# A change to a kernel

A Trainium2 kernel in Tile. Each change is traced through the code before it is run; then its result is given, and at the end why.

## The inputs

From the reference program:

~~~python
D_MODEL = 1024
BATCH = 1
SEQ = 1024
DEPTH = 1
DEC_BATCH = 8
DEC_SEQ = 4
PAST_LEN = 8192
PAGE_SIZE = 128
N_META = 16
D_MIX = 2 * D_MODEL
D_CONV_GRP = D_MODEL
D_SSM = D_MIX - D_CONV_GRP
SSM_HEAD_DIM = 64
SSM_HEADS = D_SSM // SSM_HEAD_DIM
SSM_GROUPS = 2
SSM_STATE = 128
SSM_CONV = 4
CHUNK = 128
CONF_KERNEL = 31
FFN_KERNEL = 3
D_FF = 2816
GN = SSM_GROUPS * SSM_STATE
XBC_DIM = D_SSM + 2 * GN
OFF_Z = 2 * D_CONV_GRP
OFF_XBC = OFF_Z + D_SSM
OFF_DT = OFF_XBC + XBC_DIM
IN_PROJ_DIM = OFF_DT + SSM_HEADS
EPS = 1e-5
kernel_name = "hymba_conformer_ssd_convffn_step"
_first_inputs = setup_inputs
_narrow_inputs = setup_inputs
~~~

The reference program's inputs, by name, type and shape:

~~~text
x_prompt: float32 [1, 1024, 1024]
x_sample: float32 [8, 4, 1024]
state_conf_conv: float32 [1, 8, 30, 1024]
state_xbc_conv: float32 [1, 8, 3, 1536]
state_ssm: float32 [1, 8, 16, 64, 128]
state_ffn_conv: float32 [1, 8, 2, 5632]
meta_tokens: float32 [16, 1024]
norm_mix_g: float32 [1, 1024]
w_in: float32 [1, 1024, 4624]
conf_conv_w: float32 [1, 31, 1024]
conf_conv_b: float32 [1, 1024]
conf_ln_g: float32 [1, 1024]
conf_ln_b: float32 [1, 1024]
ssm_conv_w: float32 [1, 4, 1536]
ssm_conv_b: float32 [1, 1536]
dt_bias: float32 [1, 16]
a_log: float32 [1, 16]
d_skip: float32 [1, 16]
ssm_norm_g: float32 [1, 1024]
w_out: float32 [1, 2048, 1024]
norm_ffn_g: float32 [1, 1024]
w_up: float32 [1, 1024, 5632]
ffn_conv_w: float32 [1, 3, 5632]
ffn_conv_b: float32 [1, 5632]
w_down: float32 [1, 2816, 1024]
norm_final_g: float32 [1024]
~~~

## The kernel

This version passes the check below. Parts that the changes do not touch are left out, as marked.

~~~python
from contextlib import ExitStack, contextmanager
import concourse.bass as bass
import concourse.tile as tile
from concourse import mybir
from concourse._compat import with_exitstack
F = mybir.dt.float32
R = mybir.dt.float32r
AF = mybir.ActivationFunctionType
ALU = mybir.AluOpType
AX = mybir.AxisListType
PSUM = bass.MemoryType.PSUM
P = 128
D = 1024
T = 1072
NP = 1040
NS = 32
NB = 8
KD = 8
FF = 2816
KF = 22
CH = [(0, 358), (358, 358), (716, 356)]
TT = [(128 * j, 128) for j in range(8)] + [(1024, 48)]
EPS = 1e-5
# ... lines 24 to 30 stand in the diff
CG = [(0, 352), (352, 352), (704, 352)]
CHB = 3
XB = 6
HRB = 3
FZB = 1
CRB = 1
HNA0 = True
HNA1 = True
XDA0 = True
XDA1 = True
# ... lines 41 to 46 left out
XO = 2
CONV = 1_000_000
# ... lines 49 to 52 left out
ORDER = ("p0 p1 z1 z0 x10 p2 x8 x0 x2 p3 p4 x6 z2 p5 x3 dt x7 x1 z3 s0 s0 s0 p6 s0 s0 s0 p7 x5 x4 x11 x9 s0 q0 "
         "s0 r0 z4 z7 z6 z5 l l l l l s1 s1 s1 c0 s1 q1 s1 s0 c2 s1 c3 s1 s1 c4 s1 s0 c5 s1 c6 y0 y1 r1 c7")
@with_exitstack
def hybrid_kernel(ctx: ExitStack, tc: tile.TileContext, a: dict, outs: list):
    nc = tc.nc
    (o_yp, o_ys, o_pconf, o_pxbc, o_pssm, o_pffn, o_sconf, o_sxbc, o_sssm, o_sffn) = outs
    w_in, w_out, w_up, w_down = a["w_in"][0], a["w_out"][0], a["w_up"][0], a["w_down"][0]
    @contextmanager
    def prio(p):
        old = tc.cur_priority
        tc.cur_priority = p
        yield
        tc.cur_priority = old
    const = ctx.enter_context(tc.tile_pool(name="const", bufs=1))
    wp = ctx.enter_context(tc.tile_pool(name="wp", bufs=2))
    qa = ctx.enter_context(tc.tile_pool(name="qa", bufs=4))
    qb = ctx.enter_context(tc.tile_pool(name="qb", bufs=2))
    dram = ctx.enter_context(tc.tile_pool(name="dram", bufs=1, space=bass.MemoryType.DRAM))
    ps_mm = ctx.enter_context(tc.tile_pool(name="ps_mm", bufs=PMM, space=PSUM))
    ps_bk = ctx.enter_context(tc.tile_pool(name="ps_bk", bufs=PBK, space=PSUM))
    ps_sm = ctx.enter_context(tc.tile_pool(name="ps_sm", bufs=PSM, space=PSUM))
    h_d = dram.tile([D, T], F, name="h_d")
    ob_d = dram.tile([D, T], F, name="ob_d")
    h2_d = dram.tile([D, T], F, name="h2_d")
    g0_d = dram.tile([FF, 528], F, name="g0_d")
    g1_d = dram.tile([FF, 528], F, name="g1_d")
    x_d = dram.tile([1536, T], F, name="x_d")
    y_d = dram.tile([D, T], F, name="y_d")
    z_d = dram.tile([D, T], F, name="z_d")
    acs_d = dram.tile([160, P], F, name="acs_d")
    e_d = dram.tile([160, P], F, name="e_d")
    def fmv(d):
        return d.rearrange("(k p) t -> p k t", p=P)
    def quad(nm, dt, pool=None):
        return (pool or qa).tile([P, 4, T], dt, tag="Q", name=nm)
    def chunk_tile(nm):
        return chp.tile([P, 358], F, tag="ch", name=nm)
    def bank(nm):
        return ps_bk.tile([P, 512], F, tag="bk", name=nm)
    def mm_bank(nm):
        return ps_mm.tile([P, 512], F, tag="mm", name=nm)
    def small(nm):
        return ps_sm.tile([P, 512], F, tag="sm", name=nm)
    def eo(t):
        return t.rearrange("p (m two) -> p two m", two=2)
# ... lines 98 to 117 left out
    nc.gpsimd.memset(bones[:NS, :NS], 1.0)
    b4 = bones[:NS, :NS].rearrange("p (b t) -> p b t", t=4)
# ... lines 120 to 125 left out
    bsel = const.tile([3 * NS, NB], F, name="bsel")
    for r in range(3):
        nc.gpsimd.tensor_copy(bsel[NS * r:NS * r + NS], bones[:NS, 0:NS:4])
    mhalf = const.tile([P, 1], F, name="mhalf")
    nc.gpsimd.memset(mhalf, -0.5)
    def rsqrt(dst, src, n, w=1):
        nc.vector.tensor_scalar(dst, src, EPS, None, op0=ALU.add)
        nc.gpsimd.tensor_tensor(dst, dst, mhalf[:n].to_broadcast([n, w]), op=ALU.pow)
    i16 = const.tile([32, NH], F, name="i16")
    nc.gpsimd.tensor_tensor(i16, ident[:32, 0:16], ident[:32, 16:32], op=ALU.add)
# ... lines 136 to 139 left out
    dsrc = a["d_skip"][0].rearrange("(j two) -> two j", two=2)
# ... lines 141 to 147 left out
    def chain(ins):
        ins = ins.ins
        if ins.engine in last:
            tc.add_manual_dep(ins, last[ins.engine].name,
                              mybir.DependencyInfo(mybir.DependencyClass.NoSync, mybir.DependencyReason.DATA),
                              reason="order of the start")
        last[ins.engine] = ins
# ... lines 155 to 165 left out
    def load_w(src, kk):
# ... lines 167 to 169 left out
        with prio(URGENT):
# ... lines 171 to 173 left out
    def products(w, kk, mh, ml, ci, chained=False, order=None, tick=None, ch=CH):
        hi, lo = w
        c0, n = ch[ci]
        ps = mm_bank("mm")
        for j, k in enumerate(order or range(kk)):
# ... lines 179 to 196 left out
    sc, sx, sd = ExitStack(), ExitStack(), ExitStack()
    chp = sc.enter_context(tc.tile_pool(name="chp", bufs=CHB))
    pc = sc.enter_context(tc.tile_pool(name="pc", bufs=1))
    uh, ul = qk(u_hi), qk(u_lo)
    def gate(sgs):
        def ev(ci, c0, n, ps):
            sg = chunk_tile("sg")
            with prio(URGENT):
# ... lines 205 to 207 left out
    def glu(i, sgs, gs):
        gb = planes(i)
        def ev(ci, c0, n, ps):
            sg = sgs[ci]
            with prio(URGENT):
                n0 = min(n, NP - c0)
                nc.vector.scalar_tensor_tensor(gb[:, :, 15 + c0 // 2:15 + (c0 + n0) // 2], eo(sg[:, :n0]), 1.0,
                                               eo(ps[:, :n0]), op0=ALU.add, op1=ALU.mult)
                if n0 < n:
                    nc.vector.scalar_tensor_tensor(
                        gs[:, :, 30:34], sg[:, n0:n].rearrange("p (b t) -> p b t", t=4), 1.0,
                        ps[:, n0:n].rearrange("p (b t) -> p b t", t=4), op0=ALU.add, op1=ALU.mult)
        return ev
    def planes(i):
        return gq[i // 4][:, i % 4, :].rearrange("p (two m) -> p two m", two=2)
    with ExitStack() as s0:
        with tc.using_default_side("right"):
            p0 = s0.enter_context(tc.tile_pool(name="p0", bufs=1))
# ... lines 226 to 240 left out
        uf = flat[0][:, T:T + KD * 384].rearrange("p (k t) -> p k t", k=KD)
# ... lines 242 to 248 left out
        rt = [p0.tile([P, 3], F, name=f"rt{g}") for g in range(3)]
        prs = {}
        def square(j):
            n, g = TT[j][1], j // 3
            if j % 3 == 0:
                nc.gpsimd.memset(rt[g], 1.0)
            chain(nc.scalar.activation(junk[:n], xts[j][:n], AF.Square, scale=1.0 / 32,
                                       accum_out=rt[g][:n, j % 3:j % 3 + 1]))
        def turn(j):
            (c0, n), g = TT[j], j // 3
            o = c0 - GR[g][0]
            for q in range(2):
                px = bank("px")
# ... lines 262 to 265 left out
        def rstd(g):
            chain(nc.vector.tensor_scalar(rt[g], rt[g], EPS, None, op0=ALU.add))
            nc.gpsimd.tensor_tensor(rt[g], rt[g], mhalf.to_broadcast([P, 3]), op=ALU.pow)
        def spread(g):
            chain(nc.vector.tensor_tensor(dg, ident.unsqueeze(1).to_broadcast([P, 3, P]),
                                          rt[g].unsqueeze(2).to_broadcast([P, 3, P]), op=ALU.mult))
            prs[g] = small("pr")
            chain(nc.tensor.matmul(prs[g][:, 0:3 * P], ones, dg.rearrange("p a b -> p (a b)"), start=True, stop=True))
        def two(g, i):
# ... lines 275 to 282 left out
        def high(g, i):
            u, hi, lo = two(g, i)
            chain(nc.scalar.copy(hi, u))
        def low(g, i):
            u, hi, lo = two(g, i)
# ... lines 288 to 296 left out
        def load_vectors():
            nc.sync.dma_start(rv[0:31, :], a["conf_conv_w"][0])
            for i, nm in enumerate(("conf_conv_b", "conf_ln_g", "conf_ln_b", "ssm_norm_g", "norm_ffn_g")):
                nc.sync.dma_start(rv[31 + i:32 + i, :], a[nm])
            for h, rx in enumerate(rxs):
# ... lines 302 to 305 left out
        def conv_vectors():
# ... lines 307 to 312 left out
            chain(nc.vector.tensor_tensor(fsum[:, :, 0:15], confv[:, :, 0:30:2], confv[:, :, 1:31:2], op=ALU.add))
# ... lines 314 to 329 left out
        def pair0(ci, i):
            c0, n = CH[ci]
            if i == 0:
                pss[:] = [mm_bank("mm") for _ in range(2)]
# ... lines 334 to 342 left out
        def group(g, between):
# ... lines 344 to 357 left out
            nc.gpsimd.dma_start(fmv(h_d)[:, :, c0:c0 + n], xT[g][:, :, :n])
# ... lines 359 to 375 left out
    with tc.using_default_side("right"):
        px_ = sx.enter_context(tc.tile_pool(name="pxb", bufs=2))
    def in_tile(col, evac):
        gemm(load_w(w_in[:, col:col + P], KD), KD, uh, ul, evac)
    class Rows:
# ... lines 381 to 387 left out
            return self.ex[:, k - self.w:k]
        def flush(self, force=False):
            n = len(self.todo) * self.w
            if not (len(self.todo) == self.cap or force and n):
                return
            with prio(URGENT):
                pe = small("pe")
                nc.tensor.transpose(pe[:n, 0:P], self.ex[:, 0:n], ident)
                er = self.fixed[1] if self.fixed else self.pool.tile([P, P], F, tag="er", name="er", bufs=1)
# ... lines 397 to 407 stand in the diff
            in_tile(D + i * P, gate(sgs))
        gb = planes(i)
        gs = pc.tile([P, NB, 34], F, tag="gs", name="gs", bufs=2) if i else gs0
        st = pc.tile([120, 2, P], F, tag="st", name="st", bufs=2)
        src = a["state_conf_conv"][0].rearrange("b r c -> (b r) c")[:, i * P:(i + 1) * P]
        nc.sync.dma_start(st, src.rearrange("(h r) c -> r h c", h=2))
        pst = small("pst")
        for h in range(2):
            nc.tensor.transpose(pst[:, 120 * h:120 * h + 120], st[:, h, :], ident[:120, :120])
# ... lines 417 to 423 stand in the diff
        with prio(URGENT):
            nc.scalar.activation(eo(ex[:, 0:30]), gb[:, :, 520:535], AF.Copy, scale=0.5)
            nc.scalar.activation(ex[:, 30:62].rearrange("p (b t) -> p b t", t=4), gs[:, :, 30:34], AF.Copy, scale=0.5)
        conf_rows.flush()
        with prio(URGENT + 1):
            cs = pc.tile([P, NS], F, tag="cs", name="cs", bufs=2)
            for h in range(2):
                pr = pc.tile([P, NS // 2, CW], F, tag="pr", name="pr", bufs=1)
                win = bass.AP(tensor=gs.tensor, offset=gs.offset + 136 * h, ap=[gs.ap[0], [34, 4], [1, 4], [1, CW]])
# ... lines 433 to 435 left out
                nc.vector.tensor_reduce(cs[:, 16 * h:16 * h + 16], pr, axis=AX.X, op=ALU.add)
        HP = NP // 2
        with prio(CVP if CVP is not None else tc.cur_priority):
            E, O = gb[:, 0, :], gb[:, 1, :]
            z = pc.tile([P, 536], F, tag="fz", name="fz", bufs=FZB)
            nc.vector.tensor_tensor(z[:, 0:535], O[:, 0:535], E[:, 1:536], op=ALU.add)
# ... lines 442 to 448 left out
            for j in range(1, 16):
                nc.vector.scalar_tensor_tensor(pe_[:, 0:HP + (j < 15)], E[:, j:j + HP + (j < 15)], wv(2 * j),
                                               pe_[:, 0:HP + (j < 15)], op0=ALU.mult, op1=ALU.add)
            for j in range(1, 15):
                nc.vector.scalar_tensor_tensor(po_, O[:, j:j + HP], wv(2 * j + 1), po_, op0=ALU.mult, op1=ALU.add)
            nc.scalar.activation(pz, z[:, 0:HP], AF.Identity, scale=sv(0), bias=sv(16))
            for j in range(1, 16):
                nc.vector.scalar_tensor_tensor(pz, z[:, j:j + HP], sv(j), pz, op0=ALU.mult, op1=ALU.add)
            cg = gq[i // 4][:, i % 4, :]
            ca = cg[:, 0:NP].rearrange("p (m two) -> p m two", two=2)
            nc.vector.tensor_tensor(ca[:, :, 0], pe_[:, 0:HP], po_, op=ALU.add)
            nc.vector.tensor_tensor(pz, pz, pe_[:, 1:HP + 1], op=ALU.subtract)
            nc.vector.tensor_tensor(ca[:, :, 1], pz, po_, op=ALU.subtract)
            nc.vector.tensor_scalar(cg[:, NP:T], cs, confv[:, i, 31:32], None, op0=ALU.add)
    def emit_xbc(j):
        fb = px_.tile([P, 1099], F, tag="fb", name="fb")
        fs = fb[:, 1043:1099].rearrange("p (b t) -> p b t", t=7)
        nc.gpsimd.memset(fb[:, 0:3], 0.0)
        nc.scalar.copy(fs[:, :, 0:3], xbcv[:, j, 0:24].rearrange("p (b r) -> p b r", r=3))
        def ev(ci, c0, n, ps):
            with prio(URGENT):
                n0 = min(n, NP - c0)
                nc.scalar.copy(fb[:, 3 + c0:3 + c0 + n0], ps[:, :n0])
# ... lines 472 to 476 left out
        with prio(URGENT):
            nc.scalar.copy(ex[:, 0:3], fb[:, 3 + 1037:3 + 1040])
            nc.scalar.copy(ex[:, 3:27].rearrange("p (b t) -> p b t", t=3), fs[:, :, 4:7])
        xbc_rows.flush()
        dst = px_.tile([P, 1096], F, tag="xo", name="xo", bufs=XO)
        ds = fb[:, 0:NS].rearrange("p (b t) -> p b t", t=4)
        with prio(XP):
            for k in range(4):
                w = xbcv[:, j, 24 + k:25 + k]
                if k == 0:
                    nc.scalar.activation(dst, fb[:, k:k + 1096], AF.Identity, scale=w, bias=xbcv[:, j, 28:29])
                else:
                    nc.vector.scalar_tensor_tensor(dst, fb[:, k:k + 1096], w, dst, op0=ALU.mult, op1=ALU.add)
# ... lines 490 to 497 stand in the diff
            with prio(URGENT):
# ... lines 499 to 505 stand in the diff
        wd = sp[0].tile([P, KD, 2 * NH], R, name="wdh")
        nc.scalar.copy(wd[:, :, 0:NH], raw)
        nc.vector.tensor_tensor(wd[:, :, NH:], raw, wd[:, :, 0:NH].bitcast(F), op=ALU.subtract)
        dp = sp[0].tile([32, T], F, name="dp")
        for c0, n in CH:
            ps = ps_mm.tile([P, 512], F, tag="mm", name="mm")
            for k in range(KD):
                nc.tensor.matmul(ps[:32, :n], wd[:, k, :], uh(k)[:, c0:c0 + n], start=(k == 0), stop=False)
                nc.tensor.matmul(ps[:32, :n], wd[:, k, :], ul(k)[:, c0:c0 + n], start=False, stop=(k == KD - 1))
# ... lines 515 to 517 left out
        grp = [(128 * c, 128) for c in range(8)] + [(1024, 16), (NP, NS)]
        for c, (c0, n) in enumerate(grp):
            nc.tensor.matmul(pdv[:n, c, :], dp[:, c0:c0 + n], i16, start=True, stop=True)
        q = lambda nm: sp[0].tile([P, 10, NH], F, name=nm)
        x, e, s, s2, pl = q("sx"), cdt, q("s1"), dss, acs
        nc.vector.memset(x, 0.0)
        for sl, n in ((slice(0, 8), 128), (slice(8, 9), 16), (slice(9, 10), NS)):
            w_ = sl.stop - sl.start
            nc.vector.tensor_tensor(x[:n, sl, :], pdv[:n, sl, :],
                                    dtb[:n].unsqueeze(1).to_broadcast([n, w_, NH]), op=ALU.add)
        nc.vector.scalar_tensor_tensor(e, x, -1.0, x, op0=ALU.mult, op1=ALU.min)
        nc.scalar.activation(e, e, AF.Exp)
        nc.vector.tensor_scalar(s, e, 2.0, None, op0=ALU.add)
# ... lines 531 to 535 left out
        for d in (13, 11, 9, 7, 5, 3):
            nc.vector.scalar_tensor_tensor(pl, pl, 1.0 / d, s2, op0=ALU.add, op1=ALU.mult)
        nc.vector.scalar_tensor_tensor(pl, pl, 1.0, s, op0=ALU.add, op1=ALU.mult)
        nc.vector.memset(dts, 0.0)
        for sl, n in ((slice(0, 8), 128), (slice(8, 9), 16), (slice(9, 10), NS)):
            nc.vector.scalar_tensor_tensor(dts[:n, sl, :], x[:n, sl, :], 0.0, pl[:n, sl, :],
                                           op0=ALU.max, op1=ALU.add)
# ... lines 543 to 560 left out
        for nm, dd, fn in (("ar", acs_d, AF.Copy), ("ae", e_d, AF.Exp)):
            dst = sp[0].tile([P, 2, P], F, name=nm)
            nc.scalar.activation(dst[:, 0, :], pc_[:, 0:P], fn)
            nc.scalar.activation(dst[:32, 1, :], pc_[:32, P:2 * P], fn)
            nc.sync.dma_start(dd[0:P, :], dst[:, 0, :])
            nc.sync.dma_start(dd[P:160, :], dst[:32, 1, :])
    hT = [None, None]
    sp = [None]
    left = {}
    def ssd(g, c, t0, L, mask, first=False, sample=False):
        p2 = sp[0]
        hna, xda, xdt_, xde_, rld = ((HNA0, XDA0, XDT0, XDE0, RLD0), (HNA1, XDA1, XDT1, XDE1, RLD1))[g]
        cols = slice(t0, t0 + L)
        hg = 8 * g
        xc = p2.tile([P, 6, P], F, tag="xc", name="xc", bufs=2)
        nc.sync.dma_start(xc[:, 0:4, :L], fmv(x_d)[:, 4 * g:4 * g + 4, cols])
        nc.sync.dma_start(xc[:, 4:6, :L], fmv(x_d)[:, 8 + g:11 + g:2, cols])
        Bf, Cf = xc[:, 4, :L], xc[:, 5, :L]
        pt = bank("ptx")
        for k in range(4):
            nc.tensor.transpose(pt[:L, k * P:(k + 1) * P], xc[:, k, :L], ident)
        xdt = p2.tile([P, 512], F, tag="xdt", name="xdt", bufs=2)
        if sample:
            kept = px_.tile([P, 1099], F, tag="fb", name="kept")
            xde, bt = kept[:NS, 0:512], kept[:NS, 512:640]
# ... lines 586 to 588 left out
        for dst, sc_, dve in ((xdt, dts, xdt_), (xde, dss, xde_)):
            if dve:
                nc.vector.tensor_tensor(h8(dst[:L]), h8(pt[:L]),
                                        sc_[:L, c, hg:hg + 8].unsqueeze(2).to_broadcast([L, 8, 64]), op=ALU.mult)
                continue
            for h in range(8):
                hs = slice(64 * h, 64 * h + 64)
                nc.scalar.activation(dst[:L, hs], pt[:L, hs], AF.Copy, scale=sc_[:L, c, hg + h:hg + h + 1])
# ... lines 597 to 603 left out
        if not first:
            for s in range(2):
                nc.sync.dma_start(
                    et[64 * s:64 * s + 64, :, :L],
                    e_d[16 * c + hg:16 * c + hg + 8, 0:L].rearrange("(j two) l -> two j l", two=2)[s]
# ... lines 609 to 611 left out
        elif not first:
            po = v4(bank("po"))
            for q in range(4):
                nc.tensor.matmul(po[:, q, :L], hT[g][:, q * P:(q + 1) * P], Cf, start=True, stop=True)
        pd = v4(bank("pd"))
        for q2 in range(2):
            h0 = hg + 4 * q2
            ab = p2.tile([P, 4, P], F, tag="ab", name="ab", bufs=3)
            nc.sync.dma_start(ab[:L, :, :L], acs_d[16 * c + h0:16 * c + h0 + 4, 0:L].partition_broadcast(L))
            for h in range(4):
                av, sv = ab[:L, h, :L], acs[:L, c, h0 + h:h0 + h + 1]
# ... lines 623 to 626 left out
            nc.scalar.activation(ab[:L, :, :L], ab[:L, :, :L], AF.Exp, scale=1.0 if rld else -1.0)
            nc.vector.tensor_tensor(ab[:L, :, :L], ab[:L, :, :L],
                                    cbm[:L, :L].unsqueeze(1).to_broadcast([L, 4, L]), op=ALU.mult)
            for q in (2 * q2, 2 * q2 + 1):
                for s in range(2):
                    hh = 2 * q + s
                    nc.tensor.matmul(pd[64 * s:64 * s + 64, q, :L], xdt[:L, 64 * hh:64 * hh + 64],
                                     ab[:L, hh - 4 * q2, :L], start=True, stop=True)
        src = pd
        if not first:
            if sample:
                keep = kept[:, 640:640 + 4 * NB].rearrange("p (q b) -> p q b", b=NB)
                nc.vector.tensor_copy(keep, et[:, :, 3:NS:4])
                left[g] = (keep, xde, bt)
            nc.vector.tensor_tensor(et[:, :, :L], po[:, :, :L], et[:, :, :L], op=ALU.mult)
            nc.vector.tensor_tensor(et[:, :, :L], pd[:, :, :L], et[:, :, :L], op=ALU.add)
            src = et
        if xda:
            for q in range(4):
                nc.scalar.activation(xc[:, q, :L], xc[:, q, :L], AF.Copy, scale=dbc[:, 4 * g + q:4 * g + q + 1])
            nc.vector.tensor_tensor(et[:, :, :L], src[:, :, :L], xc[:, 0:4, :L], op=ALU.add)
        for q in range(0 if xda else 4):
            nc.vector.scalar_tensor_tensor(et[:, q, :L], xc[:, q, :L], dbc[:, 4 * g + q:4 * g + q + 1],
                                           src[:, q, :L], op0=ALU.mult, op1=ALU.add)
        if not sample:
            pst = bank("pst")
# ... lines 653 to 656 left out
            else:
                if hna:
                    for h in range(8):
                        hs = slice(64 * h, 64 * h + 64)
                        nc.scalar.activation(hn[:, hs], hT[g][:, hs], AF.Copy, scale=cdt[:, c, hg + h:hg + h + 1])
# ... lines 662 to 664 left out
                nc.vector.tensor_tensor(hn, pst, hn, op=ALU.add)
            hT[g] = hn
        zt = p2.tile([P, 4, P], F, tag="zt", name="zt", bufs=2)
        nc.sync.dma_start(zt[:, :, :L], fmv(z_d)[:, 4 * g:4 * g + 4, cols])
        y = et[:, :, :L]
        nc.vector.tensor_tensor(y, y, zt[:, :, :L], op=ALU.mult)
        nc.scalar.activation(zt[:, :, :L], y, AF.Square)
        pn = small("pn")
        zs = p2.tile([P, P], F, tag="cbm", name="zs", bufs=2)
        nc.vector.tensor_reduce(zs[:, :L], zt[:, :, :L].rearrange("p q l -> p l q"), axis=AX.X, op=ALU.add)
        nc.tensor.matmul(pn[:L, 0:1], zs[:, :L], ones_g, start=True, stop=True)
        rt = p2.tile([P, 1], F, tag="rt", name="rt")
        rsqrt(rt[:L], pn[:L, 0:1], L)
        rs = p2.tile([P, P], F, tag="rs", name="rs", bufs=2)
# ... lines 679 to 691 stand in the diff
        po = v4(bank("pos"))
        for b in range(NB):
            h0 = sample_h0(g, b, (sp[0], "ab"))
            hts = sp[0].tile([P, 4, P], F, tag="xdt", name="h0T", bufs=2)
            ph = bank("ph")
            for q in range(4):
                nc.tensor.transpose(ph[:, q * P:(q + 1) * P], h0[:, q, :], ident)
            nc.scalar.copy(hts.rearrange("p q n -> p (q n)"), ph)
            for q in range(4):
                nc.tensor.matmul(po[:, q, 4 * b:4 * b + 4], hts[:, q, :], Cf[:, 4 * b:4 * b + 4],
                                 start=True, stop=True)
        return po
    def sample_states(g):
        dec, xde, bt = left[g]
        def stack(t, f, rows):
            h1, h2, lo = [t[NS * r:NS * r + NS] for r in rows]
            nc.scalar.copy(h1, f)
            nc.scalar.copy(h2, f)
            nc.vector.tensor_tensor(lo, f, h1.bitcast(F), op=ALU.subtract)
        rr = px_.tile([P, 1099], R, tag="fb", name="rr")
        x3, t3, b3 = rr[:, 0:512], rr[:, 512:640], rr[:, 640:896].rearrange("p (b n) -> p b n", n=P)
        stack(x3, xde[:NS], (0, 2, 1))
        stack(t3, bt[:NS], (0, 1, 2))
        for b0 in range(0, NB, 2):
            nc.vector.tensor_tensor(b3[:3 * NS], t3[:3 * NS].bitcast(F).unsqueeze(1).to_broadcast([3 * NS, 2, P]),
                                    bsel[:, b0:b0 + 2].unsqueeze(2).to_broadcast([3 * NS, 2, P]), op=ALU.mult)
            phs = [bank("phs") for _ in range(2)]
            for q in range(4):
# ... lines 720 to 738 stand in the diff
        yield lambda: ssd(g, 8, 1024, 16, tri)
        yield lambda: ssd_state_out(g)
# ... lines 741 to 751 stand in the diff
                pts.append(pt)
            mv = p2.tile([P, 4], F, tag="mv", name="mv", bufs=2)
            nc.vector.bn_aggr(mv[:n, 0:2], bs[:n])
            rsqrt(mv[:n, 2:3], mv[:n, 1:2], n)
            nc.vector.scalar_tensor_tensor(mv[:n, 3:4], mv[:n, 0:1], -1.0, mv[:n, 2:3],
                                           op0=ALU.mult, op1=ALU.mult)
            cn = p2.tile([P, D], F, tag="cn", name="cn", bufs=2)
            for h in range(2):
                cv = cn[:n, 512 * h:512 * h + 512]
                if h < CND:
                    nc.vector.tensor_scalar(cv, pts[h][:n], mv[:n, 2:3], mv[:n, 3:4], op0=ALU.mult, op1=ALU.add)
                else:
                    nc.scalar.activation(cv, pts[h][:n], AF.Identity, scale=mv[:n, 2:3], bias=mv[:n, 3:4])
            cns.append(cn)
        for q in range(4):
            pb = bank("pb").rearrange("p (k c) -> p k c", k=2)
            for k in range(2):
                kk = 2 * q + k
                for (o, n), cn in zip(parts, cns):
                    nc.tensor.transpose(pb[:, k, o:o + n], cn[:n, kk * P:(kk + 1) * P], ident[:n, :n])
                nc.scalar.activation(cf[kk // 4][:, kk % 4, b0:b0 + w], pb[:, k, 0:w], AF.Silu,
                                     scale=confv[:, kk, 32:33], bias=confv[:, kk, 33:34])
            if q % 2:
                c = cf[q // 2][:, :, b0:b0 + w]
                hi = c_hi[q // 2][:, :, b0:b0 + w]
                (nc.vector.tensor_copy if HID else nc.scalar.copy)(hi, c)
                nc.vector.tensor_tensor(c_lo[q // 2][:, :, b0:b0 + w], c, hi.bitcast(F), op=ALU.subtract)
    c_hi, c_lo, y_hi, y_lo = [], [], [], []
    def row_tile(nm):
        return px_.tile([P, 1096], F, tag="xo", name=nm, bufs=XO)[:, 0:T]
    def split_y(p, g, tiles):
        c0, n = HALF[p]
        for k in range(4 * g, 4 * g + 4):
            t = tiles()
            nc.sync.dma_start(t[:, :2 * n], y_d[k * P:(k + 1) * P, c0:c0 + 2 * n])
            sg = confv[:, k, 34:35]
            nc.scalar.activation(y_hi[p][:, k, :], t[:, :2 * n], AF.Copy, scale=sg)
            nc.vector.scalar_tensor_tensor(y_lo[p][:, k, :], t[:, :2 * n], sg, y_hi[p][:, k, :].bitcast(F),
                                           op0=ALU.mult, op1=ALU.subtract)
    def y_quads(p, pool):
# ... lines 792 to 797 stand in the diff
        nc.sync.dma_start(hr[:, F0:T], h_d[rows, F0:T])
        def ev(ci, c0, n, ps):
# ... lines 800 to 806 stand in the diff
        rf = tiles()[:20, :]
        cc = slice(t0 * P, (t0 + nt) * P)
        nc.sync.dma_start(rf[0:16, :nt * P], a["state_ffn_conv"][0].rearrange("b r c -> (b r) c")[:, cc])
        nc.sync.dma_start(rf[16:19, :nt * P], a["ffn_conv_w"][0][:, cc])
        nc.sync.dma_start(rf[19:20, :nt * P], a["ffn_conv_b"][:, cc])
        def turn():
            pv = small("pv")
            for k in range(nt):
# ... lines 815 to 822 stand in the diff
    for it, item in enumerate(items):
        kind = item[0]
        if kind == "p":
            emit_pair(int(item[1:]))
        elif kind == "x":
            emit_xbc(int(item[1:]))
        elif kind == "z":
            emit_z(int(item[1:]))
        elif kind == "d":
            with tc.using_default_side("right"), tc.tile_pool(name="pdt", bufs=1) as sp[0], prio(URGENT + 3):
                emit_dt()
            with tc.using_default_side("right"):
                sp[0] = sd.enter_context(tc.tile_pool(name="ssd", bufs=1))
# ... lines 836 to 838 left out
        elif kind == "q":
            ssd(int(item[1:]), 9, NP, NS, btri, sample=True)
        elif kind == "r":
            sample_states(int(item[1:]))
        elif kind == "l":
            if not c_hi:
                sc.close()
                lnp = lns.enter_context(tc.tile_pool(name="pln", bufs=1))
                c_hi.extend(quad(f"c_hi{i}", R) for i in range(2))
                c_lo.extend(quad(f"c_lo{i}", R) for i in range(2))
            with prio(LNP if LNP is not None else tc.cur_priority):
                ln_part(lnp, gq, *lblocks.pop(0))
            if not lblocks:
                lns.close()
                pfv = ctx.enter_context(tc.tile_pool(name="pfv", bufs=1))
                ffnv = pfv.tile([P, 44, 20], F, name="ffnv")
        elif item == "c0":
            first2 = [out_c(m) for m in range(2)]
            for ci in range(3):
                for w, ev in first2:
                    gemm(w, KD, qk(c_hi), qk(c_lo), ev, (ci,), CHO)
        elif kind == "c":
            w, ev = out_c(int(item[1:]))
            gemm(w, KD, qk(c_hi), qk(c_lo), ev, ch=CHO)
        elif kind == "y":
            g = int(item[1:])
# ... lines 865 to 891 stand in the diff
    H[1] = quad("H1", F, qb).rearrange("p k t -> p (k t)")[:, :8 * 528].rearrange("p (k t) -> p k t", k=8)
    tq.append(quad("tq4", R, qb))
    slots = [(q, i) for q in tq for i in range(4)]
    moving = [{}, {}]
    def put(p, nm, pair):
        n = HALF[p][1]
        for hl, (q, i) in enumerate(pair):
            off = 4 * 266 * i
            moving[p][nm, hl] = q.rearrange("p k t -> p (k t)")[:, off:off + 4 * n].rearrange("p (k t) -> p k t", k=4)
    for j, nm in enumerate(("B11", "B21", "B22", "T2", "T1", "T3", "T4")):
        put(0, nm, slots[2 * j:2 * j + 2])
# ... lines 903 to 914 left out
    tick.after = False
    class Rstd:
        def __init__(self, p, ab):
            self.n = HALF[p][1]
            self.ab = ab
            self.rt = rts[ab]
            self.cut = [(o, min(P, self.n - o)) for o in range(0, self.n, P)]
        def sums(self):
            o0, rt = self.ab * self.n, self.rt
            with prio(URGENT):
                pn = small("pn")
                nc.vector.memset(rt, 1.0)
                for i, (o, w) in enumerate(self.cut):
                    chain(nc.tensor.matmul(pn[:w, i:i + 1], sq[:, o0 + o:o0 + o + w], ones_d, start=True, stop=True))
                for i, (o, w) in enumerate(self.cut):
                    nc.vector.tensor_scalar(rt[:w, i:i + 1], pn[:w, i:i + 1], EPS, None, op0=ALU.add)
                nc.gpsimd.tensor_tensor(rt, rt, mhalf.to_broadcast([P, 3]), op=ALU.pow)
        def spread(self):
            o0, rt = self.ab * self.n, self.rt
            with prio(URGENT):
                pr = small("pr")
                for i, (o, w) in enumerate(self.cut):
                    dg = dgs[i % 2]
                    nc.vector.tensor_scalar(dg[:w, :w], ident[:w, :w], rt[:w, i:i + 1], None, op0=ALU.mult)
                    chain(nc.tensor.matmul(pr[:, o:o + w], ones[:w, :], dg[:w, :w], start=True, stop=True))
                nc.scalar.copy(rsb[:, o0:o0 + self.n], pr[:, :self.n])
    def split(p, nm, src):
        hi, lo = moving[p][nm, 0], moving[p][nm, 1]
        nc.scalar.copy(hi, src)
        nc.vector.tensor_tensor(lo, src, hi.bitcast(F), op=ALU.subtract)
    def blocks(p):
        n, h = HALF[p][1], H[p]
        return h[:, 0:4, 0:n], h[:, 0:4, n:2 * n], h[:, 4:8, 0:n], h[:, 4:8, n:2 * n]
    def prepare(p):
        n, h = HALF[p][1], H[p]
# ... lines 950 to 954 left out
        for nm, b in (("B21", 2), ("B12", 1), ("B22", 3)):
            split(p, nm, blocks(p)[b])
# ... lines 957 to 963 left out
        split(p, "T1", b11)
        sub(b21, b21, b22)
        split(p, "T3", b12)
        split(p, "T4", b21)
    turns = []
    def out_y(p):
        c0, n = HALF[p]
        ch = [(0, n), (n, n)]
        yk = lambda l: (lambda k: l[p][:, k, :])
# ... lines 973 to 981 stand in the diff
                cs = slice(ci * n, ci * n + n)
# ... lines 983 to 989 stand in the diff
                if last_m:
# ... lines 991 to 997 stand in the diff
                    if m:
                        nc.vector.tensor_tensor(sq[:, cs], sq[:, cs], t[:, cs], op=ALU.add)
            if p == 0:
                if m in (0, 2):
                    split_y(1, m // 2, lambda: tmp_tile("yt"))
                elif m > 2:
                    turns.append(ffn_rows_in(8 * (m - 3), lambda: tmp_tile("rf")))
            if m > 3 and p == 0 or turns and p == 1:
                turns.pop(0)()
            if p == 1 and m == 0:
                turns.append(ffn_rows_in(40, lambda: tmp_tile("rf")))
# ... lines 1009 to 1015 left out
    for nm, j in (("B11", 14), ("T4", 16), ("T3", 18), ("B21", 20), ("B22", 22), ("T2", 24), ("T1", 26)):
        put(1, nm, slots[j:j + 2])
    put(1, "B12", slots[18:20])
    ys.close()
    pf = fs_.enter_context(tc.tile_pool(name="pf", bufs=1, reuse_waits="tile"))
# ... lines 1021 to 1026 left out
    sums = shared[:, 0:KD * P].rearrange("p (k c) -> p k c", c=P)
    halves = [0]
    def unit(src, kk=KD, pool=None):
# ... lines 1030 to 1035 left out
        with prio(URGENT):
# ... lines 1037 to 1041 left out
    def pair_weights(i):
        r1, r2 = [load_raw(w_up[:, c:c + P], KD, None if i % 2 == 0 else spare[:, KD * P * j:KD * P * (j + 1)])
                  for j, c in enumerate((i * P, (KF + i) * P))]
        a11, a12, a21, a22 = r1[:, 0:4, :], r1[:, 4:8, :], r2[:, 0:4, :], r2[:, 4:8, :]
        s1, s2 = sums[:, 0:4, :], sums[:, 4:8, :]
        u1 = unit(r1)
        with prio(URGENT):
            nc.vector.tensor_tensor(s1, a21, a22, op=ALU.add)
            nc.vector.tensor_tensor(s2, s1, a11, op=ALU.subtract)
        u2 = unit(sums)
        with prio(URGENT):
            nc.vector.tensor_tensor(a21, a11, a21, op=ALU.subtract)
        u3 = unit(r2)
        with prio(URGENT):
# ... lines 1056 to 1058 left out
    def block(w, p, ps, st, mv, start):
        hi, lo = w[st]
        bh, bl = moving[p][mv, 0], moving[p][mv, 1]
        n = HALF[p][1]
# ... lines 1063 to 1067 left out
    def places(p, t):
        fb = fbs[p][t]
        if p == 0:
            return [[(fb[:, 0:266], slice(0, 266))], [(fb[:, 266:532], slice(0, 266))]]
        smp = fb[:, 498:546].rearrange("p (b t) -> p b t", t=6)[:, :, 2:6]
        return [[(fb[:, 2:266], slice(0, 264))], [(fb[:, 266:498], slice(0, 232)), (smp, slice(232, 264))]]
    def like(dst, src):
        return src.rearrange("p (b t) -> p b t", t=4) if len(dst.shape) == 3 else src
    def snapshot(ps, pl):
        with prio(URGENT):
            for dst, c in pl:
                nc.scalar.copy(dst, like(dst, ps[:, c]))
    def classic(i, p, ws):
        for t, (a1, a2) in enumerate(ws):
            for j in range(2):
                ps = (bank if t else mm_bank)("C")
# ... lines 1084 to 1087 left out
    def stage(i, p, w):
        X, Y, Z = {}, {}, {}
        g, v = places(p, 0), places(p, 1)
        def add(ps, pl):
            with prio(URGENT):
                for dst, c in pl:
                    nc.vector.tensor_tensor(dst, like(dst, ps[:, c]), dst, op=ALU.add)
        def first():
            X[0] = bank("X")
            block(w, p, X[0], "A11", "B11", True)
        def middle():
            snapshot(X[0], g[0])
            Y[0] = mm_bank("Y")
            block(w, p, Y[0], "A12", "B21", True)
            add(Y[0], g[0])
            block(w, p, X[0], "S2", "T2", False)
            snapshot(X[0], g[1])
            Z[0] = mm_bank("Z")
# ... lines 1106 to 1108 left out
            add(Z[0], v[1])
        def end():
# ... lines 1111 to 1113 left out
            add(Z[0], g[1])
            finish_stage(i, p)
        return first, middle, end
    def finish_stage(i, p):
        nj = 530 if p == 0 else 544
        if p == 0:
            for t in range(2):
                dst = fbs[1][t][:, 0:2] if i else carry[:, t, :]
                nc.scalar.copy(dst, fbs[0][t][:, 530:532])
# ... lines 1123 to 1136 left out
        j0 = 2 if p == 0 else 0
        cg, cv = cgs[p][:, 0:nj], cvs[p][:, 0:nj]
        for t, co in ((0, cg), (1, cv)):
            fb, m = fbs[p][t], i + t * KF
            nc.scalar.activation(co[:, j0:nj], fb[:, j0:nj], AF.Identity, scale=ffnv[:, m, 16:17],
                                 bias=ffnv[:, m, 19:20])
            for k in range(1, 3):
                nc.vector.scalar_tensor_tensor(co[:, j0:nj], fb[:, k + j0:k + nj], ffnv[:, m, 16 + k:17 + k],
                                               co[:, j0:nj], op0=ALU.mult, op1=ALU.add)
        nc.scalar.activation(cg[:, j0:nj], cg[:, j0:nj], AF.Silu)
# ... lines 1147 to 1161 stand in the diff
    classic(1, 0, ws[1])
    classic(1, 1, ws[1])
    classic(0, 1, ws[0])
    combine(1)
    spare = quad("spare", F, qb).rearrange("p k t -> p (k t)")
    KP = [(0, 8), (8, 8), (16, 6)]
    def g_tiles(c):
        n = CG[c][1]
        pools = [qa] * 4 if c % 2 == 0 else [qb, qb, qa2, qa2]
        qs = [quad(f"g{c}_{i}", R, pl).rearrange("p k t -> p (k t)") for i, pl in enumerate(pools)]
        return [lambda k, w=1, h=h: qs[2 * (k // 12) + h][:, (k % 12) * n:(k % 12 + w) * n] for h in range(2)]
    def load_g(c, g, k, raw):
        c0, n = CG[c]
        rv = raw.rearrange("p (k t) -> p k t", k=2)
        for d, o in ((g0_d, 0), (g1_d, 528)):
# ... lines 1177 to 1183 left out
    for i in range(2, KF):
        w = pair_weights(i)
        for p in range(2):
# ... lines 1187 to 1190 left out
            if (i, p) == (KF - 1, 1):
                g = g_tiles(0)
                for j, k in enumerate(range(0, KF, 2)):
# ... lines 1194 to 1198 left out
    fs_.close()
    pb_ = ctx.enter_context(tc.tile_pool(name="pb", bufs=1, reuse_waits="tile"))
    gf = pb_.tile([P, D], F, name="gf")
    nc.sync.dma_start(gf, a["norm_final_g"].partition_broadcast(P))
    def down(c, g, after):
        c0, n = CG[c]
# ... lines 1205 to 1207 left out
        for m in range(KD):
            h = pb_.tile([P, 352], F, tag="hc", name="hc", bufs=12)
            nc.sync.dma_start(h, h2_d[m * P:(m + 1) * P, 16 + c0:16 + c0 + n])
            ps = (mm_bank if m % 2 else bank)("mmd")
# ... lines 1212 to 1218 left out
            with prio(URGENT):
                nc.vector.tensor_tensor(h, ps[:, :n], h, op=ALU.add)
# ... lines 1221 to 1228 left out
    def final_norm(c, hc, j, banks):
        o, n = [(0, 128), (128, 128), (256, 96)][j]
        yt = pb_.tile([P, D], F, tag="yt", name="yt", bufs=2)
        ss = pb_.tile([P, 4], F, tag="ss", name="ss", bufs=4)
        pts = []
        for h in range(2):
            pt = banks("pty")
            for k in range(4):
                nc.tensor.transpose(pt[:n, k * P:(k + 1) * P], hc[4 * h + k][:, o:o + n], ident)
            nc.scalar.activation(yt[:n, 512 * h:512 * h + 512], pt[:n], AF.Square, scale=1.0 / 32,
                                 accum_out=ss[:n, h:h + 1])
            pts.append(pt)
        nc.vector.tensor_tensor(ss[:n, 2:3], ss[:n, 0:1], ss[:n, 1:2], op=ALU.add)
        rsqrt(ss[:n, 3:4], ss[:n, 2:3], n)
        for h in range(2):
            hs = slice(512 * h, 512 * h + 512)
# ... lines 1245 to 1252 stand in the diff
    after = []
    for c in range(3):
        hc, g = down(c, g, after)
        after = [lambda c=c, hc=hc, j=j, b=b: final_norm(c, hc, j, b) for j, b in enumerate((bank, small, bank))]
    for fn in after:
        fn()
_INS = ["x_prompt", "x_sample", "state_conf_conv", "state_xbc_conv", "state_ssm", "state_ffn_conv", "meta_tokens",
        "norm_mix_g", "w_in", "conf_conv_w", "conf_conv_b", "conf_ln_g", "conf_ln_b", "ssm_conv_w", "ssm_conv_b",
        "dt_bias", "a_log", "d_skip", "ssm_norm_g", "w_out", "norm_ffn_g", "w_up", "ffn_conv_w", "ffn_conv_b",
        "w_down", "norm_final_g"]
_OUTS = [(1, 1024, 1024), (8, 4, 1024), (1, 1, 30, 1024), (1, 1, 3, 1536), (1, 1, 16, 64, 128), (1, 1, 2, 5632),
         (1, 8, 30, 1024), (1, 8, 3, 1536), (1, 8, 16, 64, 128), (1, 8, 2, 5632)]
def kernel(**inputs):
# ... lines 1266 to 1276 left out
    outs = [nc.dram_tensor(f"out_{i}_dram", shape, _mybir.dt.float32, kind="ExternalOutput").ap()
            for i, shape in enumerate(_OUTS)]
# ... lines 1279 to 1282 left out
~~~

## The check

Each version is built for the chip and then run in the instruction-level simulator with its race detector on. The run must end, and the outputs must be finite and agree with the reference within bounds. A version can fail by a data race, a semaphore race, a deadlock, NaN or inf, wrong values, a read of memory that it has not written, or a refusal by the build. The simulator fills memory that was never written with NaN and refuses most reads of bytes that still belong to an earlier tile. Tile gives a tile its slot at its first write; tiles of one tag take their slots in the order in which the code first writes them, while other ready work may be reordered; a deadlock over slots is found when the kernel is built.

## Change 1, to the kernel above

~~~diff
--- before.py
+++ after.py
@@ -24,7 +24,7 @@
 CW = 31
 NH = 16
 URGENT = 1
-CND, HID = 0, False
+CND, HID = 1, False
 F0 = 12
 CHO = [(F0, 354), (F0 + 354, 354), (F0 + 708, 352)]
 HALF = [(F0, 266), (F0 + 532, 264)]
@@ -397,11 +397,12 @@
                 nc.scalar.copy(er[:n, :], pe[:n, 0:P])
             for j, dsts in enumerate(self.todo):
                 for dst, r0, r1 in dsts:
-                    nc.sync.dma_start(dst, er[j * self.w + r0:j * self.w + r1, :])
+                    nc.gpsimd.dma_start(dst, er[j * self.w + r0:j * self.w + r1, :])
             self.todo = []
     conf_rows, xbc_rows = Rows(px_, "c", 2, 62), Rows(px_, "x", 3, 27)
-    with prio(CONV):
-        nc.gpsimd.dma_start(o_sconf[0][:, 0:26, :], a["state_conf_conv"][0][:, 4:30, :])
+    def old_rows(ins):
+        with tc.issue_after(ins.ins):
+            nc.gpsimd.dma_start(o_sconf[0][:, 0:26, :], a["state_conf_conv"][0][:, 4:30, :])
     def emit_pair(i):
         sgs = []
         if i:
@@ -417,7 +418,9 @@
         nc.scalar.activation(gs[:, :, 0:30], pst[:, 0:240].rearrange("p (b r) -> p b r", r=30), AF.Copy, scale=2.0)
         if i:
             nc.gpsimd.memset(gb[:, :, 0:15], 0.0)
-            nc.gpsimd.memset(gb[:, :, 535:536], 0.0)
+            ins = nc.gpsimd.memset(gb[:, :, 535:536], 0.0)
+            if i == 3:
+                old_rows(ins)
             in_tile(i * P, glu(i, sgs, gs))
         cc = slice(i * P, (i + 1) * P)
         ex = conf_rows.slot([(o_pconf[0, 0][:, cc], 0, 30), (o_sconf[0][:, 26:30, cc], 30, 62)])
@@ -490,8 +493,8 @@
             cs = bass.AP(tensor=dst.tensor, offset=dst.offset + 1043, ap=[dst.ap[0], [7, NB], [1, 4]])
             nc.scalar.activation(dst[:, 0:NP], dst[:, 0:NP], AF.Silu)
             nc.scalar.activation(ds, cs, AF.Silu)
-            nc.sync.dma_start(x_d[j * P:(j + 1) * P, 0:NP], dst[:, 0:NP])
-            nc.sync.dma_start(x_d[j * P:(j + 1) * P, NP:T], fb[:, 0:NS])
+            nc.scalar.dma_start(x_d[j * P:(j + 1) * P, 0:NP], dst[:, 0:NP])
+            nc.scalar.dma_start(x_d[j * P:(j + 1) * P, NP:T], fb[:, 0:NS])
     def emit_z(j):
         zt = px_.tile([P, 1096], F, tag="xo", name="zo", bufs=XO)[:, 0:T]
         def ev(ci, c0, n, ps):
@@ -499,7 +502,7 @@
                 nc.scalar.copy(zt[:, c0:c0 + n], ps[:, :n])
         in_tile(2 * D + j * P, ev)
         nc.scalar.activation(zt, zt, AF.Silu)
-        nc.sync.dma_start(z_d[j * P:(j + 1) * P, :], zt)
+        nc.scalar.dma_start(z_d[j * P:(j + 1) * P, :], zt)
     def emit_dt():
         raw = sp[0].tile([P, KD, NH], F, name="wdr")
         nc.sync.dma_start(raw, w_in[:, 4608:4624].rearrange("(k p) c -> p k c", p=P))
@@ -679,13 +682,13 @@
         nc.scalar.activation(rs[:L, :L], ident[:L, :L], AF.Copy, scale=rt[:L])
         nc.tensor.matmul(pn[:, P:P + L], ones[:L, :], rs[:L, :L], start=True, stop=True)
         nc.vector.tensor_tensor(y, y, pn[:, P:P + L].unsqueeze(1).to_broadcast([P, 4, L]), op=ALU.mult)
-        nc.sync.dma_start(fmv(y_d)[:, 4 * g:4 * g + 4, cols], y)
+        nc.gpsimd.dma_start(fmv(y_d)[:, 4 * g:4 * g + 4, cols], y)
     def sample_h0(g, b, place):
         pool, tag = place
         if tag == "ab":
             h0 = pool.tile([P, 4, P], F, tag=tag, name="h0", bufs=3)
         else:
-            h0 = pool.tile([P, 2 * HALF[0][1]], F, tag=tag, name="h0")[:, 0:512].rearrange("p (q n) -> p q n", n=P)
+            h0 = pool.tile([P, 4 * 266], F, tag=tag, name="h0", bufs=3)[:, 0:512].rearrange("p (q n) -> p q n", n=P)
         nc.sync.dma_start(h0, a["state_ssm"][0, b, 8 * g:8 * g + 8].rearrange("(q two) p n -> (two p) q n", two=2))
         return h0
     def sample_off(g, Cf):
@@ -720,19 +723,19 @@
                 nc.tensor.matmul(phs[q // 2][:, 256 * (q % 2):256 * (q % 2) + 256], x3[:3 * NS, q * P:(q + 1) * P],
                                  b3[:3 * NS], start=True, stop=True)
             for b in range(b0, b0 + 2):
-                h0 = sample_h0(g, b, (pyt, "yt") if g else (sp[0], "ab"))
+                h0 = sample_h0(g, b, (pw, "tmp") if g else (sp[0], "ab"))
                 for q in range(4):
                     o = 256 * (q % 2) + P * (b - b0)
                     nc.vector.scalar_tensor_tensor(h0[:, q, :], h0[:, q, :], dec[:, q, b:b + 1],
                                                    phs[q // 2][:, o:o + P], op0=ALU.mult, op1=ALU.add)
-                nc.sync.dma_start(o_sssm[0, b, 8 * g:8 * g + 8].rearrange("(q two) p n -> (two p) q n", two=2), h0)
+                nc.gpsimd.dma_start(o_sssm[0, b, 8 * g:8 * g + 8].rearrange("(q two) p n -> (two p) q n", two=2), h0)
     def ssd_state_out(g):
         ph = bank("ph")
         for q in range(4):
             nc.tensor.transpose(ph[:, q * P:(q + 1) * P], hT[g][:, q * P:(q + 1) * P], ident)
         hs = sp[0].tile([P, 4, P], F, tag="zt", name="hs", bufs=2)
         nc.scalar.copy(hs.rearrange("p q n -> p (q n)"), ph)
-        nc.sync.dma_start(o_pssm[0, 0, 8 * g:8 * g + 8].rearrange("(q two) p n -> (two p) q n", two=2), hs)
+        nc.gpsimd.dma_start(o_pssm[0, 0, 8 * g:8 * g + 8].rearrange("(q two) p n -> (two p) q n", two=2), hs)
     def ssd_group(g):
         for c in range(8):
             yield lambda c=c: ssd(g, c, 128 * c, 128, tri, first=(c == 0))
@@ -741,11 +744,12 @@
     def ln_part(p2, cf, b0, w):
         cns = []
         parts = [(o, min(P, w - o)) for o in range(0, w, P)]
-        for o, n in parts:
+        for i, (o, n) in enumerate(parts):
+            pool = mm_bank if b0 < 512 and i == 0 else bank
             bs = p2.tile([P, 2, 6], F, tag="bs", name="bs", bufs=2)
             pts = []
             for h in range(2):
-                pt = bank("pt")
+                pt = pool("pt")
                 for k in range(4):
                     nc.tensor.transpose(pt[:n, k * P:(k + 1) * P], cf[h][:, k, b0 + o:b0 + o + n], ident)
                 nc.vector.bn_stats(bs[:n, h, :], pt[:n])
@@ -792,6 +796,9 @@
         for lst, nm in ((y_hi, "y_hi"), (y_lo, "y_lo")):
             q = quad(nm, R, pool)
             lst.append(q.rearrange("p k t -> p (k t)")[:, :16 * HALF[p][1]].rearrange("p (k t) -> p k t", k=8))
+    def load_hr(p, m):
+        c0, n = HALF[p]
+        nc.sync.dma_start(H[p][:, m, 0:2 * n], ob_d[m * P:(m + 1) * P, c0:c0 + 2 * n])
     def out_c(m):
         hr = row_tile("hr")
         rows = slice(m * P, (m + 1) * P)
@@ -800,7 +807,7 @@
             with prio(URGENT):
                 nc.vector.tensor_tensor(hr[:, c0:c0 + n], ps[:, :n], hr[:, c0:c0 + n], op=ALU.add)
             if ci == 2:
-                nc.sync.dma_start(ob_d[rows, F0:T], hr[:, F0:T])
+                nc.gpsimd.dma_start(ob_d[rows, F0:T], hr[:, F0:T])
         return load_w(w_out[0:D, rows], KD), ev
     def ffn_rows_in(t0, tiles):
         nt = min(8, 44 - t0)
@@ -815,8 +822,20 @@
                 nc.tensor.transpose(pv[:, 20 * k:20 * k + 20], rf[:, k * P:(k + 1) * P], ident[:20, :20])
             nc.scalar.copy(ffnv[:, t0:t0 + nt, :].rearrange("p k c -> p (k c)"), pv[:, 0:20 * nt])
         return turn
+    fs_, ys = ExitStack(), ExitStack()
+    def open_out():
+        nonlocal shared, rts, pw, sqt
+        pq = fs_.enter_context(tc.tile_pool(name="pq", bufs=1))
+        shared = pq.tile([P, 2 * 532], F, name="shared")
+        rts = [pq.tile([P, 3], F, name=f"rt{i}") for i in range(2)]
+        pw = ys.enter_context(tc.tile_pool(name="pw", bufs=1, reuse_waits="tile"))
+        sqt = pw.tile([P, 532], F, name="sqt")
+        H[0] = pw.tile([P, KD, 532], F, name="H0")
+    H = [None, None]
+    shared = rts = pw = sqt = None
+    tmp_tile = lambda nm: pw.tile([P, 4 * 266], F, tag="tmp", name=nm, bufs=3)
     lblocks = [(256 * j, 256) for j in range(4)] + [(1024, 48)]
-    lns, yts = ExitStack(), ExitStack()
+    lns = ExitStack()
     items = ORDER.split()
     last_ssd = max(i for i, t in enumerate(items) if t[0] in "sq")
     first_y = None
@@ -865,27 +884,19 @@
             if first_y is None:
                 first_y = g
                 y_quads(0, qb)
-                pyt = yts.enter_context(tc.tile_pool(name="pyt", bufs=3))
-            split_y(0, g, lambda: pyt.tile([P, 2 * HALF[0][1]], F, tag="yt", name="yt"))
+                open_out()
+                for m in range(KD - 1):
+                    load_hr(0, m)
+            split_y(0, g, lambda: tmp_tile("yt"))
         if it == last_ssd:
             assert not work[0] and not work[1]
             sd.close()
+    load_hr(0, KD - 1)
     sx.close()
     with tc.using_default_side("right"):
         qa2 = ctx.enter_context(tc.tile_pool(name="qa2", bufs=2, reuse_waits="tile"))
-    yts.close()
-    fs_ = ExitStack()
-    pq = fs_.enter_context(tc.tile_pool(name="pq", bufs=1))
-    shared = pq.tile([P, 2 * 532], F, name="shared")
     rsb, sq = shared[:, 0:532], shared[:, 532:1064]
     dgs = [bones, btri]
-    rts = [pq.tile([P, 3], F, name=f"rt{i}") for i in range(2)]
-    ys = ExitStack()
-    pw = ys.enter_context(tc.tile_pool(name="pw", bufs=1, reuse_waits="tile"))
-    hrs = [pw.tile([P, 532], F, name=f"hr{i}") for i in range(2)]
-    sqt = pw.tile([P, 532], F, name="sqt")
-    H = [pw.tile([P, KD, 532], F, name="H0"), None]
-    tmp_tile = lambda nm: pw.tile([P, 4 * 266], F, tag="tmp", name=nm, bufs=2)
     korder = [(k + 4 * first_y) % 8 for k in range(8)]
     MB = ("B11", "B21", "T2", "T1", "B12", "T3", "B22", "T4")
     tq = [quad(f"tq{i}", R) for i in range(4)]
@@ -973,9 +984,10 @@
         if p == 0:
             y_quads(1, qa2)
         for m in range(KD):
-            hr = hrs[m % 2]
-            nc.sync.dma_start(hr[:, :2 * n], ob_d[m * P:(m + 1) * P, c0:c0 + 2 * n])
             w = load_w(w_out[D:2 * D, m * P:(m + 1) * P], KD)
+            if p:
+                for i in {0: (0, 1, 2), KD - 2: (), KD - 1: ()}.get(m, (m + 2,)):
+                    load_hr(p, i)
             t = sqt if m else sq
             last_m = m == KD - 1
             for ci in range(2):
@@ -983,7 +995,7 @@
                 ps = products(w, KD, yk(y_hi), yk(y_lo), ci, order=korder, ch=ch, tick=tick)
                 hv = H[p][:, m, cs]
                 with prio(URGENT):
-                    nc.vector.tensor_tensor(hv, ps[:, :n], hr[:, cs], op=ALU.add)
+                    nc.vector.tensor_tensor(hv, ps[:, :n], hv, op=ALU.add)
                     if last_m:
                         nc.scalar.activation(t[:, cs], hv, AF.Square)
                         nc.vector.tensor_tensor(sq[:, cs], sq[:, cs], t[:, cs], op=ALU.add)
@@ -991,7 +1003,7 @@
                     r = Rstd(p, ci)
                     pending.extend([[6, r.sums], [8, r.spread]] if ci == 0 else [[2, r.sums], [9, r.spread]])
             cs = slice(0, 2 * n)
-            nc.sync.dma_start(h2_d[m * P:(m + 1) * P, c0:c0 + 2 * n], H[p][:, m, cs])
+            nc.gpsimd.dma_start(h2_d[m * P:(m + 1) * P, c0:c0 + 2 * n], H[p][:, m, cs])
             if not last_m:
                 with prio(URGENT):
                     nc.scalar.activation(t[:, cs], H[p][:, m, cs], AF.Square)
@@ -1147,15 +1159,15 @@
         rows = slice(i * P, (i + 1) * P)
         if p == 0:
             nc.vector.tensor_tensor(cv[:, 2:530], cv[:, 2:530], cg[:, 2:530], op=ALU.mult)
-            nc.sync.dma_start(g0_d[rows, :], cv[:, 2:530])
+            nc.gpsimd.dma_start(g0_d[rows, :], cv[:, 2:530])
         else:
             nc.vector.tensor_tensor(cv[:, 0:496], cv[:, 0:496], cg[:, 0:496], op=ALU.mult)
             of = lambda c: c[:, 498:544 + 2].rearrange("p (b t) -> p b t", t=6)[:, :, 0:4]
             sm = cg[:, 0:NS].rearrange("p (b t) -> p b t", t=4)
             cs = [bass.AP(tensor=c.tensor, offset=c.offset + 498, ap=[c.ap[0], [6, NB], [1, 4]]) for c in (cv, cg)]
             nc.vector.tensor_tensor(sm, cs[0], cs[1], op=ALU.mult)
-            nc.sync.dma_start(g1_d[rows, 0:496], cv[:, 0:496])
-            nc.sync.dma_start(g1_d[rows, 496:528], cg[:, 0:NS])
+            nc.gpsimd.dma_start(g1_d[rows, 0:496], cv[:, 0:496])
+            nc.gpsimd.dma_start(g1_d[rows, 496:528], cg[:, 0:NS])
     ws = [[tile_weights(i * P, pool), tile_weights((KF + i) * P, pool)] for i, pool in ((0, wp), (1, pf))]
     classic(0, 0, ws[0])
     prepare(1)
@@ -1245,8 +1257,9 @@
             nc.vector.scalar_tensor_tensor(yt[:n, hs], pts[h][:n], ss[:n, 3:4], gf[:n, hs],
                                            op0=ALU.mult, op1=ALU.mult)
         r0 = 352 * c + o
+        dma = nc.gpsimd if c < 2 else nc.sync
         if r0 + n <= 1024:
-            nc.sync.dma_start(o_yp[0, r0:r0 + n, :], yt[:n])
+            dma.dma_start(o_yp[0, r0:r0 + n, :], yt[:n])
         else:
             nc.sync.dma_start(o_yp[0, r0:1024, :], yt[:1024 - r0])
             nc.sync.dma_start(o_ys.rearrange("b t d -> (b t) d"), yt[1024 - r0:n])
~~~

### Trace

1. Hunks in the diff's order.
- `CND` goes 0 to 1: in `ln_part` half h=0 moves from ScalarE to VectorE.
- `Rows.flush` stores move to the GpSimd queue.
- The `o_sconf` old-row copy becomes `old_rows`, called once at i=3 under `issue_after`.
- `x_d` and `z_d` stores move to the ScalarE queue.
- `y_d`, `o_sssm`, `o_pssm`, `ob_d`, `h2_d`, `g0_d`, `g1_d` and two thirds of the `o_yp` stores move to GpSimd.
- `sample_h0` takes tag "tmp" of `pw`, 1064 columns, 3 buffers, in place of `pyt`.
- `ln_part` takes `mm_bank` for its first part when b0 < 512.
- `load_hr` loads `ob_d` straight into `H[p]`; `hrs` goes, and `hv` becomes an input and output.
- `open_out` opens `pq` and `pw` at y0; `pyt` and `yts` go.

2. `CND`. `nc.vector.tensor_scalar(cv, pts[h][:n], mv[:n, 2:3], mv[:n, 3:4], op0=ALU.mult, op1=ALU.add)` gives x·rstd − mean·rstd, which is what the Identity activation with scale and bias gives. There is one PSUM tensor input, two pointer scalars of one dtype, and an SBUF output of fp32. All start at partition 0. `mv` column 3 is written by the `scalar_tensor_tensor` just above. The operand is legal and the value is the same.

3. Do the moved stores need anything that GpSimd cannot do? Every source is an fp32 SBUF tile: `er`, `y` in `et`, `h0`, `hs`, `hr`, `H[p]`, `cv`, `cg`, `yt`. Every printed destination in DRAM is F or an fp32 output. No store casts or transposes. The two ScalarE stores are plain too. Nothing reads PSUM by DMA.

Are the later reads ordered? The Trainium skill's DMA page says that two DMAs are not ordered by their queue, so the order must come from completion semaphores. `x_d`, `y_d`, `z_d`, `ob_d`, `h2_d`, `g0_d`, `g1_d` are tiles of the `dram` pool, so write then read is tracked per tile and a wait is emitted whichever engine issues. An example: `out_c` stores `ob_d[rows, F0:T]` on gpsimd and `load_hr` reads the same rows on sync; both accesses name the tile. The same holds for the source tiles: `combine` overwrites blocks of H with `sub(b21, b21, b22)` after the `h2_d` store has been recorded as a reader.

Can the in-order GpSimd queue block for ever? The y store waits for VectorE's last multiply; the next Pool `pow` in `rsqrt` comes from a later ssd call or from independent work. The multiply depends only on a `pow` emitted before the store, so there is no cycle.

4. `old_rows`. `ins = nc.gpsimd.memset(...)` yields an object whose `.ins` is used, the same form that `chain` uses. The edge runs from a Pool DMA to a Pool memset traced before it, so it cannot close a loop. ORDER contains `p3` once, and 3 is truthy, so the copy is emitted exactly once. It writes rows 0:26; the slots write rows 26:30. The regions are disjoint, and the output stays complete.

5. `ln_part` banks. For b0=0, parts are (0,128) and (128,128). Part 0 takes two `mm` tiles, writes them by four transposes each into 512 columns, reads them by `bn_stats` and by the normalisation, then lets go. Part 1 takes two `bk` tiles. b0=256 is the same; b0=512, 768, 1024 use `bank` only. Is one pair of `mm` slots enough? `pair0` does `pss[:] = [mm_bank("mm") for _ in range(2)]` with both live together, so PMM is at least 2. The pair's release depends on the statistics and the normalisation, which take no further `mm` tile, so a later gemm merely waits. In the normalisation VectorE and ScalarE read different banks in the two halves.

6. Space. Old `pw`: hrs 2·2128 + sqt 2128 + H0 17024 + tmp 2·4256 = 31920 bytes. New `pw`: 2128 + 17024 + 3·4256 = 31920 bytes. The final layout with `qa2` (2·17152 = 34304 on the right) is unchanged. During y0 to c7 the right side holds `pxb` instead: fb 8792 and xo 8768 plus small row tiles, below 34304. The ssd pool is gone by then, as the last item in "sq" is the `s1` before c6, where `sd.close()` runs. `pln` closed with the last `l`. It fits.

Stack order: `pfv` is already open, then pq, then pw; `ys.close()` still comes before `pf` opens on `fs_`.

7. Names. `nonlocal shared, rts, pw, sqt` needs bindings in the kernel function; `shared = rts = pw = sqt = None` supplies them. `H[0] = ...` only mutates the list, and `H = [None, None]` stands before the loop. `tmp_tile` reads `pw` when called. `sample_states(1)` at r1 comes after y0, so `pw` is set; `sample_states(0)` uses `sp[0]`, still open then.

8. The "tmp" ring, three slots. y0 writes four tiles (the fourth reuses slot 0 after its activation and subtraction), y1 four more, r1 eight `h0`. In r1, b=0: the DMA fills 512 of 1064 columns, four `scalar_tensor_tensor` run, then the store. Readers stay inside written columns: 532 or 528 in `split_y`, 512 in `h0`. `rf` holds one slot until its `turn`; there are now three slots instead of two. Lines 950 to 963 are unseen, but any user there gains a slot.

9. `load_hr`, who writes first? At y0, m = 0..6 are loaded; c0 emitted rows 0 and 1 and c2..c6 the rest up to 6. Row 7 comes from c7, after r1, and `load_hr(0, KD - 1)` stands after the loop. So each load follows its store in program order. Columns F0 to F0+532 = 544 lie inside the stored F0:T.

For p=1: m=0 loads 0,1,2; m=1 loads 3; m=5 loads 7; m=6 and 7 load none. That is all eight rows, each before its use, e.g. row 3 at m=1 against `hv` at m=3. Columns 544 to 1072 are 528 wide, and H1 is viewed 8·528.

Does the in-place add alias badly? `hv` is both input and output over identical elements, with `ps` the only PSUM input. The square and the `h2_d` store read after it.

10. H1's first write moves from the add to the load at m=0. Its qb slot comes free when `y_hi[0]` or `y_lo[0]` is finished by out_y(0), all emitted earlier. `tq4` is the other claimant of two slots, whose old holders both end with out_y(0). Either order of claim gets a slot. The sync queue may stall behind that load, but the weights out_y(0) needs were issued before it.

H0's early load lands on bytes of closed pools whose readers were all emitted; with `reuse_waits="tile"` it still waits for those on its own bytes. No wait points forward.

11. Final norm: c=2, j=2 has r0 = 704+256 = 960, 960+96 = 1056 > 1024, so the split branch runs on sync; other stores use `dma`. All rows are still written.

12. Weighing: no step found a fault. The riskiest new access is the early load of `ob_d` into `H[0]`; it is closed by `load_hr(0, KD - 1)` standing after c7 and by tracking on the `ob_d` tile. What stays uncertain is any hidden use of tmp slots and slot order around `prepare`. The forecast is that the version should pass.

Verdict before the run: it passes the check (chance of passing: 87 in 100).

### Result

The version passed the check. It also gave the right result on a Trainium2 chip.

## Why change 1 passed

A near version produced NaN or inf:

~~~text
NonfiniteError: ob_d_79 has 68096 nan elements, 100%
~~~

From that version to this one:

~~~diff
--- before.py
+++ after.py
@@ -886,5 +886,5 @@
                 y_quads(0, qb)
                 open_out()
-                for m in range(KD):
+                for m in range(KD - 1):
                     load_hr(0, m)
             split_y(0, g, lambda: tmp_tile("yt"))
@@ -892,4 +892,5 @@
             assert not work[0] and not work[1]
             sd.close()
+    load_hr(0, KD - 1)
     sx.close()
     with tc.using_default_side("right"):
~~~

The riskiest move is `load_hr`, which reads `ob_d` straight into `H[0]` early in the schedule. Rows of `ob_d` are written by `out_c`: c0 emits rows 0 and 1, c2 to c6 emit rows 2 to 6, and `ORDER` ends "c6 y0 y1 r1 c7". At y0 row 7 therefore has no store yet.

The kept version loops `for m in range(KD - 1)` there and places `load_hr(0, KD - 1)` after the item loop, so c7's store is traced first and Tile has a write for the load to wait on.

The near version used `range(KD)` at y0. Its eighth load read rows 896 to 1023 before any code wrote them, so dependency tracking had only a later store to hold back. The message fits: 68096 = 128 × 532 elements, all NaN, which is one `load_hr(0, m)` of `2 * n` = 532 columns. The message names the `ob_d` tile but not the row; row 7 follows from the two lines that differ.

The deciding rule comes from the code and the message: a tracked load is ordered after writes traced before it, and a never-written float DRAM tile reads as NaN. For p=1 the loads stand in `out_y`, where all eight rows have been stored by earlier code.

The trace in hindsight. Step 9 decided it: row 7 comes from c7, after r1, and its load stands after the loop; the near version's run confirms exactly this. Step 3 has a miscount, "The two ScalarE stores are plain too": the diff prints three `nc.scalar.dma_start` calls, two to `x_d` and one to `z_d`; all three are plain, so its conclusion stands. The byte totals of step 6 (31920 before and after) and the row schedule of step 9 recount correctly. Step 8 left open whether left-out lines use "tmp", and step 10 rested on left-out code around `prepare` and an assumed issue order of the weight loads. The pass settles that those slots and that queue order cause no deadlock in this version.

To carry over. When a change moves a load of a DRAM scratch tile earlier, check for every row that its store is traced before the load; Tile orders the load only after writes already traced.
